# A change to a kernel

A Trainium2 kernel in raw Bass for eight cores. Each change is traced through the code before it is run; then its result is given, and at the end why.

## The inputs

From the reference program:

~~~python
D_MODEL = 1024
BATCH = 8
SEQ = 8192
DEPTH = 1
DEC_BATCH = 32
DEC_SEQ = 32
C_CONV = D_MODEL // 2
CONV_K = 31
C_SGU = D_MODEL // 2
SGU_GROUPS = 4
SGU_GROUP_DIM = C_SGU // SGU_GROUPS
SGU_CHUNK = 128
D_FF = int(math.ceil((8 * D_MODEL / 3) / 256) * 256)
N_IN = 2 * C_CONV + 2 * C_SGU + 2 * D_MODEL
EPS = 1e-6
def setup_inputs(seed: int = 0) -> dict:
    key = jax.random.key(seed)
    ks = jax.random.split(key, 24)
    f32 = jnp.float32
    nrm = lambda k, s, sc: jax.random.normal(k, s, f32) * sc
    return {
        "x_prompt": nrm(ks[0], (BATCH, SEQ, D_MODEL), 1.0),
        "x_sample": nrm(ks[1], (DEC_BATCH, DEC_SEQ, D_MODEL), 1.0),
        "cache_conv": nrm(ks[2], (DEPTH, DEC_BATCH, CONV_K - 1, C_CONV), 0.5),
        "g_mix": 1.0 + nrm(ks[3], (DEPTH, D_MODEL), 0.02),
        "w_in": nrm(ks[4], (DEPTH, D_MODEL, N_IN), D_MODEL ** -0.5),
        "b_in": nrm(ks[5], (DEPTH, N_IN), 0.02),
        "w_dw": nrm(ks[6], (DEPTH, CONV_K, C_CONV), CONV_K ** -0.5),
        "b_dw": nrm(ks[7], (DEPTH, C_CONV), 0.02),
        "ln_a_g": 1.0 + nrm(ks[8], (DEPTH, C_CONV), 0.02),
        "ln_a_b": nrm(ks[9], (DEPTH, C_CONV), 0.02),
        "w_a_out": nrm(ks[10], (DEPTH, C_CONV, D_MODEL), C_CONV ** -0.5),
        "b_a_out": nrm(ks[11], (DEPTH, D_MODEL), 0.02),
        "ln_v_g": 1.0 + nrm(ks[12], (DEPTH, C_SGU), 0.02),
        "ln_v_b": nrm(ks[13], (DEPTH, C_SGU), 0.02),
        "w_s": nrm(ks[14], (DEPTH, SGU_GROUPS, SGU_CHUNK, SGU_CHUNK), SGU_CHUNK ** -0.5),
        "b_s": 1.0 + nrm(ks[15], (DEPTH, SGU_GROUPS, SGU_CHUNK), 0.1),
        "w_b_out": nrm(ks[16], (DEPTH, C_SGU, D_MODEL), C_SGU ** -0.5),
        "w_o": nrm(ks[17], (DEPTH, D_MODEL, D_MODEL), 0.5 * D_MODEL ** -0.5),
        "g_ffn": 1.0 + nrm(ks[18], (DEPTH, D_MODEL), 0.02),
        "w_ffn_in": nrm(ks[19], (DEPTH, D_MODEL, 2 * D_FF), D_MODEL ** -0.5),
        "w_ffn_out": nrm(ks[20], (DEPTH, D_FF, D_MODEL), 0.5 * D_FF ** -0.5),
        "g_final": 1.0 + nrm(ks[21], (D_MODEL,), 0.02),
    }
~~~

## The kernel

This version passes the check below. Parts that the changes do not touch are left out, as marked.

~~~python
import numpy as np
from contextlib import ExitStack
import concourse.bass as bass
import concourse.mybir as mybir
from concourse.bass_utils import run_bass_kernel_spmd
F32 = mybir.dt.float32
BF16 = mybir.dt.bfloat16
AF = mybir.ActivationFunctionType
ALU = mybir.AluOpType
D = 1024
SEQ = 8192
NCORE = 8
CC = 512
CS = 512
KW = 31
DFF = 2816
NJ = DFF // 128
EPS = 1e-6
TP = 512
# ... lines 20 to 23 left out
        st.append(dict(name=name, src="w_in", nk=8, k0=0, cols=[(c0, 512)]))
    st.append(dict(name="b_out", src="w_b_out", nk=4, k0=0, cols=[(0, 1024)]))
    st.append(dict(name="a_out", src="w_a_out", nk=4, k0=0, cols=[(0, 1024)]))
    for h in range(2):
        st.append(dict(name=f"wo{h}", src="w_o", nk=8, k0=0, cols=[(h * 512, 512)]))
# ... lines 29 to 31 left out
    st.append(dict(name="fi5", src="w_ffn_in", nk=8, k0=0, cols=[(2560, 256), (DFF + 2560, 256)]))
# ... lines 33 to 57 left out
def build_program(n_prompt=SEQ // TP):
# ... lines 59 to 61 left out
    S = n_prompt
    ITERS = [[0, S]] + [[n] for n in range(1, n_prompt)]
    NIT = len(ITERS)
    SEQUENCE = [m for it in ITERS for m in it]
    SLOTS = {m: [0, 1, 2, 3] for m in range(n_prompt)}
    SLOTS[S] = [4]
# ... lines 68 to 87 left out
    def tiles(t):
        return [(m, i) for m in ITERS[t] for i in range(nt(m))]
# ... lines 90 to 95 left out
    cch = din("cch", [120, CC])
    g_mix = din("g_mix", [D])
    w_in = din("w_in", [D, 4096])
    b_in = din("b_in", [4096])
# ... lines 100 to 105 left out
    ln_v_g = din("ln_v_g", [CS])
    ln_v_b = din("ln_v_b", [CS])
    w_s = din("w_s", [4, 128, 128])
    b_s = din("b_s", [4, 128])
    w_b_out = din("w_b_out", [CS, D])
    w_o = din("w_o", [D, D])
    g_ffn = din("g_ffn", [D])
    w_ffn_in = din("w_ffn_in", [D, 2 * DFF])
    w_ffn_out = din("w_ffn_out", [DFF, D])
    g_final = din("g_final", [D])
# ... lines 116 to 125 left out
    def sb(name, shape, dt):
        return es.enter_context(nc.sbuf_tensor(name, list(shape), dt))
    def sem(name):
        return es.enter_context(nc.semaphore(name))
    with es:
# ... lines 131 to 135 left out
        RR = sb("RR", [128, NJ, 640], BF16)
        gl = sb("gl", [128, 4, 544], BF16)
        gls = sb("gls", [128, 4, 248], BF16)
        acc = sb("acc", [128, 4, 640], F32)
        glf = sb("glf", [128, 4, 128], F32)
        usb = sb("usb", [128, 4, 640], BF16)
        vhat = sb("vhat", [128, 2, CS], F32)
        vnf = sb("vnf", [128, CS], F32)
        vg = sb("vg", [128, 5, CS], BF16)
        ycsb = sb("ycsb", [128, 4, 640], BF16)
        yctm = sb("yctm", [128, 5, CC], BF16)
        sa = ycsb
        ybin = sb("ybin", [128, 4, 640], BF16)
        t1 = sb("t1", [128, 2, TP], BF16)
        stf = sb("stf", [128, CC], F32)
        hst = glf[:].rearrange("p a b -> p (a b)")
# ... lines 152 to 155 left out
        wsT = sb("wsT", [128, 4, 128], BF16)
        wsTb = sb("wsTb", [128, 4, 128], BF16)
        cst = sb("cst", [128, 4, 128], F32)
        csts = sb("csts", [128, 4, 128], F32)
        gvb = sb("gvb", [128, CS], F32)
        bvb = sb("bvb", [128, CS], F32)
        bsb = sb("bsb", [128, 4, 128], F32)
        gfb = sb("gfb", [128, D], F32)
        gnb = [sb("gmb", [128, D], F32), sb("gffb", [128, D], F32)]
# ... lines 165 to 167 left out
        bzb = sb("bzb", [128, CS], F32)
# ... lines 169 to 176 left out
        lnb = sb("lnb", [128, 2, 5], F32)
        ps = es.enter_context(nc.psum_tensor("ps", [128, 8, 512], F32))
        wsn = vhat[:, 0, :].rearrange("p (g s) -> p g s", s=128)
        wsTf = vhat[:, 1, :].rearrange("p (g s) -> p g s", s=128)
# ... lines 181 to 188 stand in the diff
                if d < n:
                    return home[:, d * 128:(d + 1) * 128]
                d -= n
        PSUM_STAGES = ("cst", "wdw", "wsm", "rowsum", "wss", "hist", "state", "xT", "gate", "lin",
                       "u", "v", "yt", "ga", "sgu", "sa", "gb", "ao", "bo", "wo", "hT2", "fg", "fu",
                       "fo0", "fo1", "conv")
        pe_ = {k: sem("pe_" + k) for k in PSUM_STAGES}
        ev_ = {k: sem("ev_" + k) for k in PSUM_STAGES}
        foq_ = [sem("pe_foq0"), sem("pe_foq1")]
        d_cst = sem("d_cst")
        d_late = sem("d_late")
        d_wss = sem("d_wss")
# ... lines 201 to 205 left out
        d_gm = sem("d_g_mix")
        d_xT = sem("d_xT")
        d_x0 = [sem("d_x0_%d" % i) for i in range(5)]
        d_wdw = sem("d_wdw")
        l_dgd = sem("l_diag_dve")
        l_dga = sem("l_diag_act")
# ... lines 212 to 217 stand in the diff
        c_idb = sem("c_idb")
        s_vb = sem("v_bias")
        l_mask = sem("l_mask")
        l_wsT = sem("l_wsT")
        l_cst = sem("l_cst")
        l_csts = sem("l_csts")
        l_zero2 = sem("l_zero2")
        l_mask2 = sem("l_mask2")
# ... lines 226 to 242 left out
        s_sg = sem("sgu_sum")
        s_mg = sem("merge_done")
        def early_hT2(t):
            return tiles(t)[:-4]
# ... lines 247 to 258 stand in the diff
            T2 = tiles(t)
            more = t + 1 < NIT
# ... lines 261 to 266 stand in the diff
            if t == 0:
                order += [("xT", m, i) for m, i in tiles(1)]
            order += [("yt", m, i) for m, i in T2]
            order += [("gb", m, i) for i in range(4, 8) for m in M]
            order += [("sa", m, i) for m in M for i in range(4)]
            order += [("bo", m, c) for c in range(8) for m in M]
            order += [("ao", m, c) for c in range(8) for m in M]
            if more:
                order += [("gate", m, i) for i in range(4) for m in ITERS[t + 1]]
            order += [("wo", m, 2 * i + h) for m, i in T2 for h in range(2)]
            if more:
                order += [("hT2", *x) for x in early_hT2(t)]
                order += [("lin", m, i) for i in range(4) for m in ITERS[t + 1]]
                order += [("hT2", *x) for x in T2 if x not in early_hT2(t)]
                order += [("v", m, i) for m, i in tiles(t + 1)]
                order += [("state", m, 0) for m in ITERS[t + 1] if m in STATES]
            else:
                order += [("hT2", *x) for x in T2]
            order += [(kind, m, j) for _, groups in FFN_STAGES for kind, j, _ in groups for m in M]
            order += [("fo0", m, i) for m, i in T2]
            if t == 0 and NIT > 2:
                order += [("xT", m, i) for m, i in tiles(2)]
            order += [("fo1", m, i) for m, i in T2]
        PLACE = {key: g for g, key in enumerate(order)}
        assert len(PLACE) == len(order)
        CNT = {}
        _seen = {}
        for key in order:
# ... lines 295 to 298 left out
        def bank(stage, m, i):
            return PLACE[stage, m, i] % 8
# ... lines 301 to 321 left out
        LOADS = [(-1, "a_gate"), (-1, "a_lin"), (-1, "v")]
# ... lines 323 to 332 left out
        def cast(g):
            return LOADS[g][0] <= keep_pass(LOADS[g][1])
# ... lines 335 to 337 left out
        CAST_LAST = max(g for g in range(len(LOADS)) if cast(g))
# ... lines 339 to 384 left out
        def x_groups(t):
            T2 = tiles(t)
            return [[x] for x in T2] if t == 0 else [T2]
# ... lines 388 to 395 left out
        def tensor_program(pe):
            taken = [0]
            def weights(t, name):
                g = LOAD_NO[t, name]
                pe.wait_ge(landing(g), ring_landed(g))
                return slot_view(g)
            def take_bank(stage, m, i):
                assert order[taken[0]] == (stage, m, i), (order[taken[0]], stage, m, i)
# ... lines 404 to 407 left out
                return bank(stage, m, i)
# ... lines 409 to 416 left out
            def project(stage, m, i, W, w0):
                b = take_bank(stage, m, i)
                h = hT[IT_OF[m] % 2]
                for kc in range(8):
                    ins = pe.matmul(psf(b, width(m)), lhsT=W[:, kc, w0:w0 + 128],
                                    rhs=h[:, kc, cols(m)], start=(kc == 0), stop=(kc == 7))
                ins.then_inc(pe_[stage], 1)
            def gate_groups(t, W):
                if t < 3:
                    pe.wait_ge(ev_["xT"], cnt("xT", *tiles(t)[-1]))
                else:
                    pe.wait_ge(d_xT, xT_landed(t))
                for i in range(4):
                    for m in ITERS[t]:
                        project("gate", m, i, W, i * 128)
            def lin_group(t, i, W):
# ... lines 433 to 439 stand in the diff
                                       in_=hst[0:120, cc * 128:(cc + 1) * 128],
                                       identity=ident_f[0:120, 0:120])
                ins.then_inc(pe_["hist"], 1)
            def state_groups(t):
                for m in ITERS[t]:
                    if m in STATES:
                        pe.wait_ge(s_glf, 4 * (STATES.index(m) + 1))
                        b = take_bank("state", m, 0)
                        for cc in range(4):
                            ins = pe.transpose(out=ps[:, b, cc * 128:(cc + 1) * 128],
                                               in_=glf[:, cc, :], identity=ident_f[:])
                        ins.then_inc(pe_["state"], 1)
            def conv_diag(m):
                for cc in range(4):
                    pe.wait_ge(ev_["lin"], cnt("lin", m, cc))
                    b = take_bank("conv", m, cc)
                    T = width(m)
                    for k in range(KW):
                        if m == S:
                            rhs = gls[:, cc, 0:248].rearrange("p (s r) -> p s r", r=62)[:, :, k:k + 32]
                            out = psf(b, 128).rearrange("p (s r) -> p s r", r=32)
                        else:
                            rhs = gl[:, cc, k:k + T]
                            out = psf(b, T)
                        ins = pe.matmul(out, lhsT=diag(cc, k), rhs=rhs, start=(k == 0),
                                        stop=(k == KW - 1))
                    ins.then_inc(pe_["conv"], 1)
            def conv_rows(t):
                if t == 0:
                    pe.wait_ge(ev_["conv"], cnt("conv", ITERS[0][-1], 3))
# ... lines 470 to 477 left out
            def v_groups(t):
                W = weights(t - 1, "v")
                h = hT[t % 2]
                for m, i in tiles(t):
# ... lines 482 to 484 left out
                    if t == 0:
                        pe.matmul(psf(b), lhsT=ident_f[:], rhs=bzb[:], start=True, stop=False,
                                  skip_group_check=True)
                    for kc in range(8):
                        ins = pe.matmul(psf(b), lhsT=h[:, kc, tcol(m, i)], rhs=W[:, kc, :],
                                        start=False, stop=(kc == 7), skip_group_check=True)
                    ins.then_inc(pe_["v"], 1)
            def gb_groups(t, hh):
                W = weights(t, "gb%d" % hh)
                for i in range(4):
                    for m in ITERS[t]:
                        project("gb", m, hh * 4 + i, W, i * 128)
            pe.wait_ge(d_cst, 16 * len(VEC_ROWS))
            pe.wait_ge(c_idf, 1)
            b = take_bank("cst", 0, 0)
            pe.transpose(out=psf(b, 128), in_=vrows[:], identity=ident_f[:]).then_inc(pe_["cst"], 1)
            pe.wait_ge(d_wdw, 16)
            b = take_bank("wdw", 0, 0)
            for cc in range(4):
                ins = pe.transpose(out=ps[:, b, cc * 128:(cc + 1) * 128],
                                   in_=wdwr[:, cc * 128:(cc + 1) * 128], identity=ident_f[:])
            ins.then_inc(pe_["wdw"], 1)
# ... lines 507 to 535 stand in the diff
                ins = pe.transpose(out=ps[:, b, g * 128:(g + 1) * 128], in_=wsn[:, g, :],
                                   identity=ident_f[:])
            ins.then_inc(pe_["wss"], 1)
            for t in range(NIT):
                M = ITERS[t]
                h_now = hT[t % 2]
                if t == 0:
                    v_groups(0)
                W = weights(t, "u")
# ... lines 545 to 550 stand in the diff
                        for m in M:
                            project("ga", m, hh * 4 + i, W, i * 128)
                pe.wait_ge(ev_["wss"], 1)
                pe.wait_ge(l_wsT, 1)
                for m, i in tiles(t):
                    wsx = wsTb if m == S else wsT
                    pe.wait_ge(s_vg, tcnt(m, i))
                    b = take_bank("sgu", m, i)
                    for g in range(4):
                        ins = pe.matmul(ps[:, b, g * 128:(g + 1) * 128],
                                        lhsT=vg[:, SLOTS[m][i], g * 128:(g + 1) * 128],
# ... lines 562 to 571 left out
                for m in M:
                    for cc in range(4):
                        b = take_bank("sa", m, cc)
                        for i in range(nt(m)):
                            ins = pe.transpose(out=psb(b)[:, i * 128:(i + 1) * 128],
                                               in_=yctm[:, SLOTS[m][i], cc * 128:(cc + 1) * 128],
                                               identity=ident_b[:])
                        ins.then_inc(pe_["sa"], 1)
                Wb = weights(t, "b_out")
                pe.wait_ge(ev_["sgu"], cnt("sgu", *tiles(t)[-1]))
                for c in range(8):
                    for m in M:
                        b = take_bank("bo", m, c)
                        for kc in range(4):
                            ins = pe.matmul(psf(b, width(m)), lhsT=Wb[:, kc, c * 128:(c + 1) * 128],
                                            rhs=ybin[:, kc, cols(m)], start=(kc == 0), stop=(kc == 3))
                        ins.then_inc(pe_["bo"], 1)
                Wa = weights(t, "a_out")
                pe.wait_ge(ev_["sa"], cnt("sa", M[-1], 3))
# ... lines 591 to 598 left out
                    gate_groups(t + 1, weights(t, "a_gate"))
                W0 = weights(t, "wo0")
                W1 = weights(t, "wo1")
                pe.wait_ge(s_mg, 8 * (ORD[M[-1]] + 1))
                for m, i in tiles(t):
                    for h in range(2):
                        b = take_bank("wo", m, 2 * i + h)
                        W = W0 if h == 0 else W1
# ... lines 607 to 611 left out
                if t + 1 < NIT:
                    for m, k in early_hT2(t):
                        to_hT("hT2", m, k)
                    W = weights(t, "a_lin")
# ... lines 616 to 625 left out
                for name, groups in FFN_STAGES:
                    W = weights(t, name)
# ... lines 628 to 630 left out
                for h in range(2):
# ... lines 632 to 637 left out
                    for q in range(3):
                        W = weights(t, "fo%d%d" % (h, q))
                        nk = 8 if q < 2 else 6
                        pe.wait_ge(ev_["fu"], cnt("fu", M[-1], 8 * q + nk - 1))
# ... lines 642 to 652 left out
        def scalar_program(act):
            squares = []
            def square(which, m, i):
                k = SLOTS[m][i]
                if which == 0:
                    t = IT_OF[m]
                    if t == 0:
                        act.wait_ge(d_x0[k], 16)
                    else:
                        act.wait_ge(d_xst, 16 * t)
                    src = x_tile(m, i)
                else:
                    st, c = ("wo", cnt("wo", m, 2 * i + 1)) if which == 1 else ("fo1", cnt("fo1", m, i))
                    act.wait_ge(ev_[st], c)
                    src = xa[:, k, :]
                if len(squares) >= 2:
                    act.wait_ge(sq_[squares[-2][0]], squares[-2][1])
                act.activation(out=junk[:, len(squares) % 2, :], in_=src, func=AF.Square,
                               accum_out=ss[:, which, k:k + 1]).then_inc(sq_[which], 1)
                squares.append((which, tcnt(m, i)))
            def root(which, group):
                (m, i), (m1, i1) = group[0], group[-1]
                a, b = SLOTS[m][i], SLOTS[m1][i1] + 1
                act.wait_ge(sq_[which], tcnt(m1, i1))
                act.activation(out=sd[:, which, a:b], in_=ss[:, which, a:b], func=AF.Sqrt,
                               scale=1.0 / D, bias=epst[:]).then_inc(sd_[which], 1)
            def from_hT(stage, m, i):
                act.wait_ge(pe_[stage], cnt(stage, m, i))
                act.activation(out=hT[IT_OF[m] % 2][:, :, tcol(m, i)],
                               in_=psb(bank(stage, m, i)).rearrange("p (k t) -> p k t", t=128),
                               func=AF.Copy).then_inc(ev_[stage], 1)
# ... lines 684 to 714 left out
            def gate_sigmoids(t):
                for i in range(4):
                    for m in ITERS[t]:
                        gated("gate", m, i, RR[:, 16 + i, cols(m)], AF.Sigmoid, col("b_in", 4 + i))
            def history():
                act.wait_ge(pe_["hist"], 1)
                b = bank("hist", 0, 0)
                for cc in range(4):
                    ins = act.activation(
                        out=gls[:, cc, 0:248].rearrange("p (s r) -> p s r", r=62)[:, :, 0:30],
                        in_=ps[:, b, cc * 120:(cc + 1) * 120].rearrange("p (s r) -> p s r", r=30),
                        func=AF.Copy)
                ins.then_inc(ev_["hist"], 1)
            def state_rows(t):
                for m in ITERS[t]:
                    if m in STATES:
                        act.wait_ge(pe_["state"], cnt("state", m, 0))
                        if STATES.index(m) == 1:
                            act.wait_ge(d_state, 16 * (4 if STATES[0] == S else 1))
                        act.activation(out=stf[:], in_=psf(bank("state", m, 0)),
                                       func=AF.Copy).then_inc(ev_["state"], 1)
            def gb_sigmoids(t, hh):
                for i in range(4):
                    for m in ITERS[t]:
                        c = hh * 4 + i
                        gated("gb", m, c, RR[:, 8 + c, cols(m)], AF.Sigmoid, col("b_in", 24 + c))
            def conv_bias(m):
                for cc in range(4):
                    gated("conv", m, cc, ycsb[:, cc, cols(m)], AF.Identity, col("b_dw", cc))
            def v_bias(t):
                for m, i in tiles(t):
                    prev = bank_free("v", m, i)
                    act.wait_ge(prev[0], prev[1])
                    act.activation(out=psf(bank("v", m, i)), in_=bzb[:], func=AF.Copy).then_inc(s_vb, 1)
            def x_transposes(t):
                for m, i in tiles(t):
# ... lines 751 to 784 stand in the diff
            for d in range(2, 4 * KW, 3):
# ... lines 786 to 798 stand in the diff
            for t in range(NIT):
                M = ITERS[t]
                T2 = tiles(t)
                if t > 0:
                    for m, i in tiles(t - 1):
                        square(2, m, i)
                    root(2, tiles(t - 1))
                if t == 0:
                    v_rows(0)
                for m in M:
# ... lines 809 to 814 stand in the diff
                for hh in range(2):
                    for i in range(4):
                        for m in M:
                            c = hh * 4 + i
                            gated("ga", m, c, RR[:, c, cols(m)], AF.Sigmoid, col("b_in", 16 + c))
# ... lines 820 to 829 left out
                for m in M:
                    for cc in range(4):
                        act.wait_ge(pe_["sa"], cnt("sa", m, cc))
                        act.activation(out=sa[:, cc, cols(m)],
                                       in_=psb(bank("sa", m, cc))[:, 0:width(m)],
                                       func=AF.Silu, scale=col("ln_a_g", cc),
                                       bias=col("ln_a_b", cc)).then_inc(ev_["sa"], 1)
                if t + 1 < NIT:
                    gate_sigmoids(t + 1)
                for m, i in T2:
                    square(1, m, i)
                    root(1, [(m, i)])
# ... lines 842 to 847 left out
                if t + 1 < NIT:
                    v_rows(t + 1)
                    state_rows(t + 1)
# ... lines 851 to 857 left out
                if t + 2 < NIT:
                    root(0, tiles(t + 2))
                    act.wait_ge(pe_["fu"], cnt("fu", M[-1], NJ - 1))
# ... lines 861 to 868 left out
        def vector_program(dve):
            tap = {t: 0 for t in range(1, NIT)}
            def conv_to(t, upto):
                while t in tap and tap[t] < upto:
# ... lines 873 to 887 left out
                    if k == KW - 1:
                        dve.wait_ge(pe_["ao"], cnt("ao", ITERS[t - 1][-1], 7))
# ... lines 890 to 892 left out
            def normal(which, m, i):
                k = SLOTS[m][i]
# ... lines 895 to 902 left out
                dve.scalar_tensor_tensor(out=htm[:, g % 4, :], in0=src, scalar=rs_[:, which, k:k + 1],
                                         in1=gnb[which][:], op0=ALU.mult,
                                         op1=ALU.mult).then_inc(s_htm[which], 1)
            def inverse(which, group, n):
                (m, i), (m1, i1) = group[0], group[-1]
                a, b = SLOTS[m][i], SLOTS[m1][i1] + 1
# ... lines 909 to 912 left out
                inverse(0, g, XROOT[g[0]])
                for m, i in g:
                    normal(0, m, i)
            def y_normal(t, steps):
# ... lines 917 to 924 stand in the diff
                    if steps:
                        conv_to(t + 1, min(TAPS, tap[t + 1] + steps))
            def stats(which, stage, m, i, src):
                k = SLOTS[m][i]
# ... lines 929 to 932 left out
            def ln_finish(which, m, i):
                k, n = SLOTS[m][i], tcnt(m, i)
# ... lines 935 to 941 left out
            def glu(t):
                for m in ITERS[t]:
                    if 0 < m < S:
                        dve.tensor_copy(out=gl[:, :, 0:30], in_=gl[:, :, TP:TP + 30]).then_inc(
                            s_halo, 1)
                        dve.wait_ge(s_halo, m)
                for i in range(4):
                    for m in ITERS[t]:
                        T = width(m)
                        dve.wait_ge(pe_["lin"], cnt("lin", m, i))
                        dve.wait_ge(ev_["gate"], cnt("gate", m, i))
                        b = bank("lin", m, i)
                        sig = RR[:, 16 + i, cols(m)]
                        if m in STATES:
                            k = STATES.index(m)
                            if k == 1:
                                dve.wait_ge(pe_["state"], 1)
                            dve.scalar_tensor_tensor(
                                out=glf[:, i, :], in0=ps[:, b, T - 128:T], scalar=col("b_in", i),
                                in1=RR[:, 16 + i, c0(m) + T - 128:c0(m) + T], op0=ALU.add,
                                op1=ALU.mult).then_inc(s_glf, 1)
                            dve.wait_ge(s_glf, 4 * k + i + 1)
                        if m == S:
                            dst = gls[:, i, 0:248].rearrange("p (s r) -> p s r", r=62)[:, :, 30:62]
                            v4 = lambda a: a.rearrange("p (s r) -> p s r", r=32)
                        else:
                            dst = gl[:, i, 30:30 + T]
                            v4 = lambda a: a
                        dve.scalar_tensor_tensor(out=dst, in0=v4(psf(b, T)), scalar=col("b_in", i),
                                                 in1=v4(sig), op0=ALU.add,
                                                 op1=ALU.mult).then_inc(ev_["lin"], 1)
            def gated_v(m, i, t):
                k = SLOTS[m][i]
# ... lines 975 to 978 left out
                if m == S:
                    dve.tensor_tensor(out=vnf[:], in0=vh, in1=gvb[:], op=ALU.mult).then_inc(s_vnf, 1)
                    dve.wait_ge(s_vnf, 1)
                    dve.tensor_copy(out=vg[:, k, :], in_=vnf[:]).then_inc(s_vg, 1)
                    dve.wait_ge(s_vg, tcnt(m, i))
                    dve.tensor_tensor(out=vnf[:], in0=vnf[:], in1=bvb[:], op=ALU.add).then_inc(s_vn2, 1)
                else:
                    dve.tensor_tensor(out=vg[:, k, :], in0=vh, in1=gvb[:], op=ALU.mult).then_inc(s_vg, 1)
            def v_rows(t):
                T2 = tiles(t)
                for m, i in T2:
                    stats(0, "v", m, i, psf(bank("v", m, i)))
# ... lines 991 to 995 left out
            dve.memset(vrows[:], 0.0).then_inc(c_mem, 1)
            dve.memset(ones_f[:], 1.0).then_inc(c_mem, 1)
            dve.memset(wdwr[:], 0.0).then_inc(c_mem, 1)
            dve.memset(epst[:], EPS).then_inc(c_mem, 1)
            dve.memset(gl[:, :, 0:30], 0.0).then_inc(c_mem, 1)
            dve.wait_ge(c_idf, 1)
            dve.tensor_copy(out=ident_b[:], in_=ident_f[:]).then_inc(c_idb, 1)
            dve.wait_ge(c_mem, 5)
# ... lines 1004 to 1009 stand in the diff
                    cc, k = d // KW, d % KW
# ... lines 1011 to 1023 stand in the diff
                    out=cst[:, g, :], in0=ps[:, b, g * 128:(g + 1) * 128],
                    scalar=col("ln_v_b", g), in1=bsb[:, g, :], op0=ALU.mult, op1=ALU.add)
                if g < 3:
                    ins.then_inc(l_cst, 1)
            ins.then_inc(ev_["rowsum"], 1)
            dve.wait_ge(l_cst, 3)
            dve.wait_ge(ev_["rowsum"], 1)
# ... lines 1031 to 1036 stand in the diff
                h_now = hT[t % 2]
                if t == 0:
                    v_rows(0)
                if t == 0:
# ... lines 1041 to 1044 left out
                for m, i in T2:
                    cstx = csts if m == S else cst
                    dve.wait_ge(pe_["sgu"], cnt("sgu", m, i))
                    dve.wait_ge(l_csts, 4)
                    b = bank("sgu", m, i)
# ... lines 1050 to 1054 left out
                    if t > 0:
                        dve.wait_ge(pe_["bo"], cnt("bo", ITERS[t - 1][-1], 7))
                    dve.tensor_tensor(out=ybin[:, :, tcol(m, i)],
                                      in0=psf(b).rearrange("p (g t) -> p g t", t=128),
                                      in1=usb[:, :, tcol(m, i)], op=ALU.mult).then_inc(ev_["sgu"], 1)
                for a, (m, i) in enumerate(T2):
                    stats(1, "yt", m, i, psb(bank("yt", m, i))[:, 0:512])
# ... lines 1062 to 1064 left out
                for c in range(8):
                    for m in M:
                        dve.wait_ge(pe_["bo"], cnt("bo", m, c))
                        dve.wait_ge(ev_["gb"], cnt("gb", m, c))
                        dve.tensor_tensor(out=h_now[:, c, cols(m)],
                                          in0=psf(bank("bo", m, c), width(m)),
                                          in1=RR[:, 8 + c, cols(m)], op=ALU.mult).then_inc(
                                              ev_["bo"], 1)
                for c in range(8):
                    for m in M:
# ... lines 1075 to 1078 left out
                        dve.wait_ge(ev_["ga"], cnt("ga", m, c))
                        dve.scalar_tensor_tensor(out=t1[:, tb, 0:T], in0=psf(bank("ao", m, c), T),
                                                 scalar=col("b_a_out", c), in1=RR[:, c, cols(m)],
                                                 op0=ALU.add, op1=ALU.mult).then_inc(ev_["ao"], 1)
                        dve.wait_ge(ev_["ao"], n)
# ... lines 1084 to 1089 stand in the diff
                        dve.wait_ge(d_xa, 16 * t)
                    for h in range(2):
                        dve.wait_ge(pe_["wo"], cnt("wo", m, 2 * i + h))
                        dve.tensor_tensor(out=xa[:, k, h * 512:(h + 1) * 512],
                                          in0=psf(bank("wo", m, 2 * i + h)),
# ... lines 1095 to 1098 left out
                if t + 1 < NIT:
                    glu(t + 1)
                    v_rows(t + 1)
                for name, groups in FFN_STAGES:
                    if name[:2] == "fu":
                        conv_to(t + 1, 14 * int(name[2]) + 6)
                    for kind, j, _ in groups:
                        if kind == "fu":
                            for m in M:
# ... lines 1108 to 1110 left out
                                dve.tensor_tensor(out=RR[:, j, cols(m)],
                                                  in0=psf(bank("fu", m, j), width(m)),
                                                  in1=RR[:, j, cols(m)], op=ALU.mult).then_inc(
# ... lines 1114 to 1117 left out
                for h in range(2):
                    conv_to(t + 1, 90 if h == 0 else 108)
                    for m, i in T2:
                        k = SLOTS[m][i]
                        st = "fo%d" % h
                        dve.wait_ge(pe_[st], cnt(st, m, i))
                        dve.tensor_tensor(out=xa[:, k, h * 512:(h + 1) * 512],
                                          in0=psf(bank(st, m, i)),
# ... lines 1126 to 1128 left out
        def gpsimd_program(pool):
# ... lines 1130 to 1132 left out
            def load_xa(t):
                if t == 0:
                    for m, i in tiles(0):
                        src = xs[:, :] if m == S else xp[i * 128:(i + 1) * 128, :]
                        pool.dma_start(out=xa[:, SLOTS[m][i], :], in_=src).then_inc(
                            d_x0[SLOTS[m][i]], 16)
                    return
                pool.wait_ge(d_yout, 16 * tcnt(*tiles(t - 1)[-1]))
                pool.dma_start(out=xa[:, 0:4, :], in_=rows_of(xs, xp, ITERS[t][0])).then_inc(d_xa, 16)
            def load_xst(t):
                if t > 1:
                    pool.wait_ge(s_htm[0], tcnt(*tiles(t - 1)[-1]))
                pool.dma_start(out=xst[:], in_=rows_of(xs, xp, ITERS[t][0])).then_inc(d_xst, 16)
            def cast_in(g):
                if g >= 4:
                    s_, v_ = slot_read(g - 4)
                    pool.wait_ge(s_, v_)
                    if kept(g - 4):
                        pool.wait_ge(d_wout[g % 4], kept_done(g - 4))
                s = stage_of(g)
                for k0, k1, w0, wn, at in cast_parts(g):
                    r0 = (s["k0"] + k0) * 128
                    src = dram_in[s["src"]][r0:r0 + (k1 - k0) * 128, w0:w0 + wn]
                    pool.dma_start(out=slot_view(g)[:, k0:k1, at:at + wn],
                                   in_=src.rearrange("(k p) n -> p k n", p=128)).then_inc(
                                       d_cast[g % 4], 16)
            def store_state(t):
                for m in ITERS[t]:
                    if m not in STATES:
                        continue
                    pool.wait_ge(ev_["state"], STATES.index(m) + 1)
                    if m == S:
# ... lines 1165 to 1169 left out
            load_xa(0)
            pool.wait_ge(c_mem, 2)
            pool.affine_select(out=ident_f[:], in_=ones_f[:], pattern=[[-1, 128]],
                               compare_op=ALU.is_equal, fill=0.0, base=0,
# ... lines 1174 to 1190 stand in the diff
                if cast(g):
                    cast_in(g)
            for t in range(NIT):
                if 0 < t < NIT - 2:
# ... lines 1195 to 1200 stand in the diff
                for m, i in tiles(t):
                    pool.wait_ge(s_yfin, tcnt(m, i))
                    dst = ys[:, :] if m == S else yp[m * TP + i * 128:m * TP + (i + 1) * 128, :]
                    pool.dma_start(out=dst, in_=xa[:, SLOTS[m][i], :]).then_inc(d_yout, 16)
# ... lines 1205 to 1209 left out
        def sync_program(sp):
            sp.wait_ge(c_mem, 1)
            for name, (r0, n) in VEC_ROWS.items():
                src = dram_in[name].rearrange("(n p) -> n p", p=128)
                sp.dma_start(out=vrows[r0:r0 + n, :], in_=src).then_inc(d_cst, 16)
            def ring_in(g):
# ... lines 1216 to 1218 left out
                sp.wait_ge(s_, v_)
                if kept(g - 4):
                    sp.wait_ge(d_wout[g % 4], kept_done(g - 4))
                f = KEEP_OF[s["name"]]
                if LOADS[g][0] == LOADS[f][0] + 1:
                    sp.wait_ge(d_wout[f % 4], kept_done(f))
                sp.dma_start(out=ring[:, g % 4, 0:w], in_=wscr[s["idx"], :, 0:w]).then_inc(
                    d_ring[g % 4], 16)
            def keep(g):
                s = stage_of(g)
                w = s["nk"] * s["ncol"]
# ... lines 1230 to 1243 stand in the diff
                    keep(held)
                    held = None
                if kept(g):
                    held = g
            for k in range(4):
                sp.wait_ge(d_wout[k], kept_done(max(g for g in range(CAST_LAST + 1)
                                                    if g % 4 == k and kept(g))))
            sp.wait_ge(d_yout, 16 * tcnt(*tiles(NIT - 1)[-1]))
            sp.wait_ge(d_state, 16 * 5)
            sp.wait_ge(d_svo, 16)
# ... lines 1254 to 1275 left out
def make_in_maps(inputs):
    f = lambda a: np.ascontiguousarray(np.asarray(a, dtype=np.float32))
    shared = {
        "g_mix": f(inputs["g_mix"][0]), "w_in": f(inputs["w_in"][0]), "b_in": f(inputs["b_in"][0]),
# ... lines 1280 to 1312 left out
~~~

## The check

Each version is built for the chip and then run in the instruction-level simulator with its race detector on. The run must end, and the outputs must be finite and agree with the reference within bounds. A version can fail by a data race, a semaphore race, a deadlock, NaN or inf, wrong values, a read of memory that it has not written, or a refusal by the build. The simulator fills memory that was never written with NaN and refuses most reads of bytes that still belong to an earlier tile.

## Change 1, to the kernel above

~~~diff
--- before.py
+++ after.py
@@ -181,8 +181,8 @@
         wdwr = stf
         def flat16(t):
             return t[:].rearrange("p a b -> p (a b)")
-        DIAG_HOME = [(acc[:].rearrange("p a b -> p (a b)").bitcast(BF16), 40), (flat16(ybin), 20),
-                     (flat16(yctm), 20), (flat16(vg), 20), (flat16(usb), 20), (flat16(t1), 8)]
+        DIAG_HOME = [(acc[:].rearrange("p a b -> p (a b)").bitcast(BF16), 40), (flat16(RR), 80),
+                     (flat16(t1), 8)]
         def diag(cc, k):
             d = cc * KW + k
             for home, n in DIAG_HOME:
@@ -212,6 +212,7 @@
         d_yout = sem("d_yout")
         d_state = sem("d_state")
         d_cb = sem("d_cb")
+        d_gb = sem("d_g_ffn_final")
         d_svo = sem("d_svo")
         c_mem = sem("c_mem")
         c_idf = sem("c_idf")
@@ -247,12 +248,10 @@
         STATES = [m for m in SEQUENCE if m in (LAST, S)]
         order = [("cst", 0, 0), ("wdw", 0, 0)]
         order += [("xT", m, i) for m, i in tiles(0)]
+        order.append(("wsm", 0, 0))
         order += [("gate", m, i) for i in range(4) for m in ITERS[0]]
-        order.append(("hist", 0, 0))
+        order += [("hist", 0, 0), ("rowsum", 0, 0)]
         order += [("lin", m, i) for i in range(4) for m in ITERS[0]]
-        order += [("wsm", 0, 0), ("rowsum", 0, 0)]
-        order += [("conv", m, i) for m in ITERS[0] for i in range(4)]
-        order += [("state", m, 0) for m in ITERS[0] if m in STATES]
         order.append(("wss", 0, 0))
         for t in range(NIT):
             M = ITERS[t]
@@ -261,6 +260,9 @@
             if t == 0:
                 order += [("v", m, i) for m, i in T2]
             order += [("u", m, i) for m in M for i in range(4)]
+            if t == 0:
+                order += [("conv", m, i) for m in M for i in range(4)]
+                order += [("state", m, 0) for m in M if m in STATES]
             order += [("ga", m, i) for i in range(8) for m in M]
             order += [("sgu", m, i) for m, i in T2]
             order += [("gb", m, i) for i in range(4) for m in M]
@@ -433,7 +435,7 @@
                 for m in ITERS[t]:
                     project("lin", m, i, W, i * 128)
             def history():
-                pe.wait_ge(d_late, 16 * 3)
+                pe.wait_ge(d_late, 16 * 4)
                 b = take_bank("hist", 0, 0)
                 for cc in range(4):
                     ins = pe.transpose(out=ps[:, b, cc * 120:(cc + 1) * 120],
@@ -507,29 +509,23 @@
             pe.wait_ge(c_idb, 1)
             for m, i in tiles(0):
                 to_hT("xT", m, i)
-            gate_groups(0, weights(-1, "a_gate"))
-            history()
-            W = weights(-1, "a_lin")
-            for i in range(4):
-                lin_group(0, i, W)
             pe.wait_ge(l_mask, 1)
             b = take_bank("wsm", 0, 0)
             for g in range(4):
                 ins = pe.transpose(out=ps[:, b, g * 128:(g + 1) * 128], in_=wsn[:, g, :],
                                    identity=ident_f[:])
             ins.then_inc(pe_["wsm"], 1)
+            gate_groups(0, weights(-1, "a_gate"))
+            history()
             pe.wait_ge(ev_["wsm"], 1)
             b = take_bank("rowsum", 0, 0)
             for g in range(4):
                 ins = pe.matmul(ps[:, b, g * 128:(g + 1) * 128], lhsT=ones_f[:],
                                 rhs=wsTf[:, g, :], start=True, stop=True)
             ins.then_inc(pe_["rowsum"], 1)
-            pe.wait_ge(l_dgd, 83)
-            pe.wait_ge(l_dga, 41)
-            pe.wait_ge(ev_["hist"], 1)
-            for m in ITERS[0]:
-                conv_diag(m)
-            state_groups(0)
+            W = weights(-1, "a_lin")
+            for i in range(4):
+                lin_group(0, i, W)
             pe.wait_ge(l_mask2, 1)
             b = take_bank("wss", 0, 0)
             for g in range(4):
@@ -545,6 +541,13 @@
                 for m in M:
                     for i in range(4):
                         project("u", m, i, W, i * 128)
+                if t == 0:
+                    pe.wait_ge(l_dgd, 83)
+                    pe.wait_ge(l_dga, 41)
+                    pe.wait_ge(ev_["hist"], 1)
+                    for m in M:
+                        conv_diag(m)
+                    state_groups(0)
                 for hh in range(2):
                     W = weights(t, "ga%d" % hh)
                     for i in range(4):
@@ -751,34 +754,29 @@
                     act.wait_ge(s_htm[0], tcnt(m, i))
                     act.dma_start_transpose(out=hT[t % 2][:, :, tcol(m, i)],
                                             in_=htm[:, HSLOT["xT", m, i] % 4, :]).then_inc(d_xT, 16)
+            act.dma_start(out=gnb[0][:], in_=g_mix.partition_broadcast(128)).then_inc(d_gm, 16)
             act.wait_ge(c_mem, 3)
             act.dma_start(out=wdwr[0:KW, :], in_=w_dw).then_inc(d_wdw, 16)
-            act.dma_start(out=gnb[0][:], in_=g_mix.partition_broadcast(128)).then_inc(d_gm, 16)
-            act.dma_start(out=wsn[:], in_=w_s.rearrange("g t s -> t g s")).then_inc(d_late, 16)
-            act.dma_start(out=hst[0:120, :], in_=cch).then_inc(d_late, 16)
-            act.dma_start(out=bzb[:], in_=b_in[1536:2048].partition_broadcast(128)).then_inc(
-                d_late, 16)
+            act.wait_ge(c_mem, 5)
+            for g in x_groups(0):
+                for m, i in g:
+                    square(0, m, i)
+                root(0, g)
             act.wait_ge(pe_["cst"], 1)
             act.activation(out=vcol[:], in_=psf(bank("cst", 0, 0), 128), func=AF.Copy).then_inc(
                 ev_["cst"], 1)
             act.wait_ge(pe_["wdw"], 1)
             act.activation(out=wcol[:], in_=ps[:, bank("wdw", 0, 0), :].rearrange(
                 "p (c k) -> p c k", k=128)[:, :, 0:32], func=AF.Copy).then_inc(ev_["wdw"], 1)
-            act.wait_ge(ev_["cst"], 1)
-            act.wait_ge(c_mem, 5)
-            for g in x_groups(0):
-                for m, i in g:
-                    square(0, m, i)
-                root(0, g)
             for m, i in tiles(0):
                 from_hT("xT", m, i)
-            act.dma_start(out=bsb[:], in_=b_s.rearrange("g t -> (g t)").partition_broadcast(
-                128)).then_inc(d_cb, 16)
+            act.wait_ge(pe_["wsm"], 1)
+            act.activation(out=wsTf[:], in_=ps[:, bank("wsm", 0, 0), :].rearrange(
+                "p (g t) -> p g t", t=128), func=AF.Copy).then_inc(ev_["wsm"], 1)
+            act.wait_ge(ev_["cst"], 1)
+            gate_sigmoids(0)
             act.dma_start(out=gvb[:], in_=ln_v_g.partition_broadcast(128)).then_inc(d_cb, 16)
             act.dma_start(out=bvb[:], in_=ln_v_b.partition_broadcast(128)).then_inc(d_cb, 16)
-            act.dma_start(out=gfb[:], in_=g_final.partition_broadcast(128)).then_inc(d_cb, 16)
-            act.dma_start(out=gnb[1][:], in_=g_ffn.partition_broadcast(128)).then_inc(d_cb, 16)
-            gate_sigmoids(0)
             history()
             act.wait_ge(ev_["wdw"], 1)
             act.wait_ge(c_idf, 1)
@@ -786,13 +784,7 @@
                 cc, k = d // KW, d % KW
                 act.activation(out=diag(cc, k), in_=ident_f[:], func=AF.Copy,
                                scale=wcol[:, cc, k:k + 1]).then_inc(l_dga, 1)
-            act.wait_ge(pe_["wsm"], 1)
-            act.activation(out=wsTf[:], in_=ps[:, bank("wsm", 0, 0), :].rearrange(
-                "p (g t) -> p g t", t=128), func=AF.Copy).then_inc(ev_["wsm"], 1)
-            conv_bias(ITERS[0][0])
-            conv_bias(ITERS[0][1])
-            state_rows(0)
-            act.wait_ge(d_late, 16 * 3)
+            act.wait_ge(d_late, 16 * 4)
             act.wait_ge(pe_["wss"], 1)
             act.activation(out=wsTb[:], in_=ps[:, bank("wss", 0, 0), :].rearrange(
                 "p (g t) -> p g t", t=128), func=AF.Copy).then_inc(ev_["wss"], 1)
@@ -809,6 +801,11 @@
                     for i in range(4):
                         gated("u", m, i, usb[:, i, cols(m)], AF.Identity, col("b_in", 8 + i))
                 if t == 0:
+                    act.dma_start(out=gnb[1][:], in_=g_ffn.partition_broadcast(128)).then_inc(d_gb, 16)
+                    act.dma_start(out=gfb[:], in_=g_final.partition_broadcast(128)).then_inc(d_gb, 16)
+                    conv_bias(M[0])
+                    conv_bias(M[1])
+                    state_rows(0)
                     for m, i in tiles(1):
                         square(0, m, i)
                     root(0, tiles(1))
@@ -917,8 +914,6 @@
                 inverse(2, tiles(t), t + 1)
                 for m, i in tiles(t):
                     k = SLOTS[m][i]
-                    if (m, i) == tiles(0)[0]:
-                        dve.wait_ge(d_cb, 16 * 5)
                     dve.scalar_tensor_tensor(out=xa[:, k, :], in0=xa[:, k, :],
                                              scalar=rs_[:, 2, k:k + 1], in1=gfb[:], op0=ALU.mult,
                                              op1=ALU.mult).then_inc(s_yfin, 1)
@@ -1004,6 +999,10 @@
             dve.wait_ge(d_gm, 16)
             for g in x_groups(0):
                 x_normal(g)
+            dve.wait_ge(ev_["wsm"], 1)
+            dve.wait_ge(pe_["wsm"], 1)
+            dve.memset(wsn[:], 0.0).then_inc(l_zero2, 1)
+            dve.tensor_copy(out=wsT[:], in_=wsTf[:]).then_inc(l_wsT, 1)
             dve.wait_ge(ev_["wdw"], 1)
             for d in range(4 * KW):
                 if d % 3 != 2:
@@ -1011,13 +1010,8 @@
                     dve.tensor_scalar(out=diag(cc, k), in0=ident_f[:], scalar1=wcol[:, cc, k:k + 1],
                                       scalar2=None, op0=ALU.mult).then_inc(l_dgd, 1)
             dve.wait_ge(ev_["cst"], 1)
-            glu(0)
-            dve.wait_ge(ev_["wsm"], 1)
-            dve.wait_ge(pe_["wsm"], 1)
-            dve.memset(wsn[:], 0.0).then_inc(l_zero2, 1)
-            dve.tensor_copy(out=wsT[:], in_=wsTf[:]).then_inc(l_wsT, 1)
             dve.wait_ge(pe_["rowsum"], 1)
-            dve.wait_ge(d_cb, 16 * 5)
+            dve.wait_ge(d_late, 16 * 4)
             b = bank("rowsum", 0, 0)
             for g in range(4):
                 ins = dve.scalar_tensor_tensor(
@@ -1031,6 +1025,8 @@
             for q in range(4):
                 dve.tensor_copy(out=csts[:, :, 32 * q:32 * q + 32],
                                 in_=cst[:, :, 0:32]).then_inc(l_csts, 1)
+            glu(0)
+            dve.wait_ge(d_cb, 16 * 2)
             for t in range(NIT):
                 M = ITERS[t]
                 T2 = tiles(t)
@@ -1084,6 +1080,8 @@
                         dve.wait_ge(ev_["bo"], cnt("bo", m, c))
                         dve.tensor_tensor(out=h_now[:, c, cols(m)], in0=t1[:, tb, 0:T],
                                           in1=h_now[:, c, cols(m)], op=ALU.add).then_inc(s_mg, 1)
+                if t == 0:
+                    dve.wait_ge(d_gb, 16 * 2)
                 for m, i in T2:
                     k = SLOTS[m][i]
                     if t > 0 and i == 0:
@@ -1174,17 +1172,18 @@
                                channel_multiplier=1).then_inc(c_idf, 1)
             for g in range(4):
                 cast_in(g)
-            load_xst(1)
-            pool.wait_ge(d_late, 16 * 3)
+            pool.wait_ge(d_late, 16 * 4)
             pool.affine_select(out=wsn[:], in_=wsn[:], pattern=[[0, 4], [-1, 128]],
                                compare_op=ALU.is_ge, fill=0.0, base=0,
                                channel_multiplier=1).then_inc(l_mask, 1)
-            for g in range(4, CAST_LAST + 1):
-                if g == 6:
-                    pool.wait_ge(d_wss, 16 * 4)
-                    pool.affine_select(out=wsn[:], in_=wsn[:], pattern=[[0, 4], [-1, 128]],
-                                       compare_op=ALU.is_ge, fill=0.0, base=0,
-                                       channel_multiplier=1).then_inc(l_mask2, 1)
+            pool.wait_ge(d_wss, 16 * 4)
+            pool.affine_select(out=wsn[:], in_=wsn[:], pattern=[[0, 4], [-1, 128]],
+                               compare_op=ALU.is_ge, fill=0.0, base=0,
+                               channel_multiplier=1).then_inc(l_mask2, 1)
+            for g in range(4, 1 + max(g for g in range(len(LOADS)) if LOADS[g][0] == 0)):
+                if LOADS[g] == (0, "gb0"):
+                    load_xst(1)
+                if LOADS[g] == (0, "b_out"):
                     store_state(0)
                 if LOADS[g] == (0, "fg1") and NIT > 2:
                     load_xst(2)
@@ -1195,6 +1194,9 @@
                     load_xst(t + 2)
                 if t + 1 < NIT:
                     store_state(t + 1)
+                for g in range(CAST_LAST + 1):
+                    if 0 < LOADS[g][0] == t and cast(g):
+                        cast_in(g)
                 if S in ITERS[t]:
                     pool.wait_ge(s_vn2, 1)
                     pool.dma_start(out=svo[:, :], in_=vnf[:]).then_inc(d_svo, 16)
@@ -1230,14 +1232,18 @@
                 sp.wait_ge(d_cast[g % 4], ring_landed(g))
                 sp.dma_start(out=wscr[s["idx"], :, 0:w], in_=ring[:, g % 4, 0:w]).then_inc(
                     d_wout[g % 4], 16)
+            sp.wait_ge(d_x0[SLOTS[S][0]], 16)
+            sp.dma_start(out=wsn[:], in_=w_s.rearrange("g t s -> t g s")).then_inc(d_late, 16)
+            sp.dma_start(out=hst[0:120, :], in_=cch).then_inc(d_late, 16)
+            sp.dma_start(out=bzb[:], in_=b_in[1536:2048].partition_broadcast(128)).then_inc(d_late, 16)
+            sp.dma_start(out=bsb[:], in_=b_s.rearrange("g t -> (g t)").partition_broadcast(
+                128)).then_inc(d_late, 16)
+            sp.wait_ge(l_zero2, 1)
+            for q in range(4):
+                sp.dma_start(out=wsn[32 * q:32 * q + 32, :, 32 * q:32 * q + 32],
+                             in_=w_s[:, 0:32, 0:32].rearrange("g t s -> t g s")).then_inc(d_wss, 16)
             held = None
             for g in range(len(LOADS)):
-                if g == 3:
-                    sp.wait_ge(l_zero2, 1)
-                    for q in range(4):
-                        sp.dma_start(out=wsn[32 * q:32 * q + 32, :, 32 * q:32 * q + 32],
-                                     in_=w_s[:, 0:32, 0:32].rearrange("g t s -> t g s")).then_inc(
-                                         d_wss, 16)
                 if not cast(g):
                     ring_in(g)
                 if held is not None:
~~~

### Trace

1. The hunks, in order.
   - `DIAG_HOME`: homes become acc (40), RR (80) and t1 (8). ybin, yctm, vg and usb leave.
   - `d_gb` is a new semaphore.
   - `order`: wsm moves ahead of gate, and rowsum behind hist. conv and state move behind u of t=0.
   - `history()` waits d_late 64 instead of 48.
   - PE prologue: the same moves, and `conv_diag`/`state_groups(0)` go behind u.
   - ACT prologue: squares come early. wsm is evacuated before the gate sigmoids. The hst, wsn, bzb and bsb loads leave. Later, gffb and gfb load on `d_gb`, followed by conv_bias and state_rows.
   - DVE: wsn zeroing and the wsT copy come before the diagonals. `glu(0)` follows csts. The d_cb wait is 32 and a d_gb wait is added.
   - Pool: both masks come before cast 4. load_xst(1) sits at gb0 and store_state(0) at b_out. Casts of passes t>0 move into the t loop.
   - SP: d_late loads and d_wss loads go at the head.

2. Diagonal homes. acc has 4*640 fp32 = 5120 bf16 = 40 blocks. RR uses 80*128 = 10240 elements = 16 rows of 640, rows 0..15 of 22. t1 has 1024 elements = 8 blocks. 128 >= 124, so every `diag` has a home. Do the gate sigmoids overwrite any? They write `RR[:, 16 + i, cols(m)]`, rows 16..19. No overlap.

3. When are rows 0..15 reused? `gated("ga", ...)` writes rows 0..7 and gb writes rows 8..15. ACT's ga evacuation follows pe_["ga"], and PE issues ga after `conv_diag`. The Trainium skill's tensor-engine page states that matmuls start and complete in program order, so pe_["ga"] implies that the conv reads ended. acc is next written by `conv_to` for pass 1, whose first printed call is in the FFN loop. By then DVE has waited pe_["sgu"], which is later than conv. t1 is written in the ao loop, also later. Closed.

4. Diagonal counts. DVE does d%3 != 2 in 0..123: 124-41 = 83. ACT does `range(2, 124, 3)`: 41. PE waits 83 and 41, plus ev_hist for gls. `conv_diag` waits ev_["lin"] for each cc. Closed.

5. Banks, with five tiles in pass 0: cst 0, wdw 1, xT 2..6, wsm 7, gate 8..15, hist 16, rowsum 17, lin 18..25, wss 26, v 27..31, u 32..39, conv 40..47, state 48 (S only, when LAST is not in pass 0). The PE program takes them in this order: xT, wsm, `gate_groups`, `history`, rowsum, lin, wss, v, u, conv, state, ga. The assertion in `take_bank` therefore agrees.

6. Does reuse of a bank close a cycle? gate 15 reuses wsm's bank; ACT evacuates wsm before `gate_sigmoids(0)`. hist and rowsum reuse gates 8 and 9, which ACT releases. lin 24 reuses hist, and ACT's `history()` comes before its diagonals. lin 25 reuses rowsum; DVE releases it without needing lin. wss 26 reuses lin 18, released by `glu(0)`, which needs pe_["lin"] and ev_["gate"] only. v 27..31 reuse lin 19..23. u 32..33 reuse lin, u 34 reuses wss, and u 35..39 reuse v. ACT evacuates wss before the loop and releases v in `v_rows(0)`. conv reuses u, which ACT drains before `conv_bias`. State reuses conv 40. No cycle appears.

7. The mask chain. SP waits d_x0 of S, which Pool issues first in `load_xa(0)`, then loads wsn on d_late. Pool waits d_late 64, masks, and raises l_mask. PE transposes wsm and ACT writes wsTf. DVE waits ev_wsm and pe_wsm, zeroes wsn and raises l_zero2. SP loads the four blocks and Pool waits d_wss 64. PE waits l_mask2. Could DVE reach the zeroing too late? Before it stand the memsets, the `ident_b` copy, the waits on c_idf, c_mem and d_gm, and the `x_normal` calls. Their fifth htm slot needs PE xT transposes, which come before wsm on PE. Closed by `pe.wait_ge(l_mask, 1)` standing after the xT loop.

8. d_late. Four DMAs of 16 give 64, and all printed waits are 64. The Trainium skill's DMA page says only the full count shows that everything landed; 64 is the total of every increment. bzb is read by PE in `v_groups(0)` after `history()` waited 64. hst shares glf: `glu(0)` writes glf after pe_["lin"], which is after the hist transposes. bsb is read by DVE after its own 64 wait. Any d_late wait in left-out lines is not visible.

9. d_cb and d_gb. gvb and bvb are two DMAs on d_cb, and DVE waits 32 before the loop, ahead of `gated_v`. gffb and gfb are two on d_gb, and DVE waits 32 at t == 0 before the wo loop, where `normal(1, ...)` first becomes possible. gfb is read in `y_normal`, after the wo loop of pass 0. Removing the wait at `tiles(0)[0]` leaves no uncovered read.

10. Constants on ACT. The squares and `root` use epst, and `act.wait_ge(c_mem, 5)` now precedes them. gmb has no memset, so its early load is free. `gate_sigmoids(0)` reads vcol after `act.wait_ge(ev_["cst"], 1)`. The diagonals keep the wait on ev_["wdw"]. DVE's cst step keeps its ev_["cst"] wait. stf doubles as wdwr; `state_rows(0)` overwrites it far behind the wdw transposes.

11. Pool and xst. ACT's `square(0, m, i)` for tiles(1) waits d_xst 16, issued at gb0's turn. Earlier casts wait on `slot_read(g - 4)`. If gb0 follows u, ga0 and ga1, its g is 6 and the slot reads of the earlier casts are gate and lin only. Even a g of 7 or 8 would wait on v or u, which ACT drains before those squares. No cycle. store_state(0) at b_out waits ev_["state"], which needs u, conv and ACT's `state_rows(0)`; none of these needs a later Pool load.

12. Casts of passes above 0. They now come after Pool has waited s_yfin of the previous pass and issued its y stores. Could pass 1 weights then be stuck behind y of pass 0? ACT issues square(2) and root(2) for tiles(t-1) at the start of pass t, before any pass-t weight. DVE's `y_normal` call position is left out. If it precedes the sgu loop there is no cycle; if it followed and u of pass 1 were cast, there would be one. `keep_pass` is left out too, so whether such casts exist is not settled. load_xst(3) at t=1 needs the tiles(2) normals; their xT places stand between fo0 and fo1 of pass 0, so that wait is met. Order over g stays ascending, so the ring slots are reused in sequence.

13. v path. vhat holds wsn and wsTf. ACT writes the v rows into vhat only after pe_["v"], behind wss and rowsum on PE. The wsT copy stands on DVE before its `v_rows(0)`. usb, vg, yctm and ybin are no longer diagonal homes, so u and v may run before conv without destroying weights.

14. Weighing. Printed lines close every moved buffer and bank. The riskiest new access is ga/gb over the diagonals in RR, closed by PE order behind pe_["ga"]. The remaining doubt is the unseen placement of `y_normal` against pass-1 casts, a possible deadlock only. The forecast is a pass.

Verdict before the run: it passes the check (chance of passing: 80 in 100).

### Result

The version passed the check. It also gave the right result on a Trainium2 chip.

## Why change 1 passed

A near version deadlocked:

~~~text
DeadlockException: Deadlock detected!
simulate(): machine quiescent with 5 timeline(s) still parked — deadlock:
  Core 0: PE waits for DVE, DVE waits for PE.
  Core 0: PE is stuck at I-255 (EventSemaphore, just before kernel.py:423): ev_rowsum (Sem129) is 0 and must be >= 1. DVE I-23775 (TensorScalarPtr, kernel.py:1020) would add 1, but comes 10 instructions after I-23765, where DVE is stuck.
  Core 0: DVE is stuck at I-23765 (EventSemaphore, just before kernel.py:956): pe_lin (Sem109) is 7 and must be >= 8. PE I-263 (Matmult, kernel.py:423) would add 1, but comes 8 instructions after I-255, where PE is stuck; 60 more instructions would add to it.
[cut]
~~~

From that version to this one (the hunks that bear on the fault; 5 others are left out):

~~~diff
--- before.py
+++ after.py
@@ -1013,7 +1011,6 @@
                                       scalar2=None, op0=ALU.mult).then_inc(l_dgd, 1)
             dve.wait_ge(ev_["cst"], 1)
-            glu(0)
             dve.wait_ge(pe_["rowsum"], 1)
-            dve.wait_ge(d_cb, 16 * 3)
+            dve.wait_ge(d_late, 16 * 4)
             b = bank("rowsum", 0, 0)
             for g in range(4):
@@ -1029,4 +1026,6 @@
                 dve.tensor_copy(out=csts[:, :, 32 * q:32 * q + 32],
                                 in_=cst[:, :, 0:32]).then_inc(l_csts, 1)
+            glu(0)
+            dve.wait_ge(d_cb, 16 * 2)
             for t in range(NIT):
                 M = ITERS[t]
~~~

The place that broke in the near version was a moved bank reuse in the first pass: rowsum now precedes lin in `order` and on PE, so one lin group takes the bank that rowsum used eight places earlier. PE can take it only after `ev_["rowsum"]` reaches 1.

DVE raises that count in the cst loop, at `ins.then_inc(ev_["rowsum"], 1)`. In this version the loop needs only `pe_["rowsum"]`, `ev_["cst"]` and `d_late` at 64, and `glu(0)` stands after the csts copies. DVE therefore frees the bank before it asks for any lin group.

The near version kept `glu(0)` in front of `dve.wait_ge(pe_["rowsum"], 1)`. Its message shows the result: PE is stuck until `ev_rowsum` is 1. DVE is stuck in front of the instruction that would add it, because `pe_lin` is 7 and must be 8, and the eighth lin group stands behind PE's wait. With two members and four i, rowsum at place 17 and lin at 18 to 25, the eighth group is place 25, in bank 1 with rowsum.

The rule, that a consumer must not wait on a producer queued behind the bank it has yet to free, comes from the code and the message.

The bsb load moved to `d_late` with it, so the cst loop's wait covers `in1=bsb[:, g, :]`.

The trace in hindsight. The forecast was right. Step 6 decided it: "lin 25 reuses rowsum; DVE releases it without needing lin" is the wait on which the near version locked, and places 17 and 25 recount correctly. Step 8 closes bsb at 64 = 4 * 16.

Two details, in steps 7 and 10, are false, and neither changes the forecast. Step 7 says that Pool issues the load of S first in `load_xa(0)`; `ITERS[0]` is `[0, S]`, so `tiles(0)` puts S last of the five loads, and SP's wait is only for a later load that waits on nothing. Step 10 says that the squares use epst; the printed `square` passes no epst, only `root` does, and `act.wait_ge(c_mem, 5)` stood ahead of both before the change too.

Steps 6 and 13 say that ACT releases the v banks and writes vhat; DVE also calls `v_rows(0)`, and the lines that show which engine does either are left out.

Steps 5 and 6 take the tile and group counts partly from left-out lines; the message's 7 of 8 lin agrees with them. Step 11 guesses the place of gb0, and step 12 leaves open where `y_normal` stands against pass-1 casts. The run ended, so neither deadlocks in the simulator. The chip run also gave the right result, for its own schedule.

To carry over. When a prologue's PE groups are reordered over rotating PSUM banks, check for each reused bank that the engine which frees it reaches that release without first waiting for the group that reuses it or for a group that PE issues after the reuse.
